# A change to a kernel

A Trainium2 kernel in raw Bass. Each change is traced through the code before it is run; then its result is given, and at the end why.

## The inputs

From the reference program:

~~~python
D_MODEL = 1024
BATCH = 1
SEQ = 256
DEPTH = 2
GRID_W = 64
CTX_LEN = 256
RET_HEADS = 4
RET_DK = 128
RET_DV = 256
RET_CHUNK = 128
RET_GAMMA_EXP0 = 5
NA_HEADS = 8
NA_DH = 64
NA_KH_MAX = 8
NA_KW = 16
FOU_GROUPS = 4
FOU_DG = 128
N_BRANCH = 3
D_FF = 2816
ROPE_BASE = 10000.0
LN_EPS = 1e-6
RET_QK_W = RET_HEADS * RET_DK
RET_V_W = RET_HEADS * RET_DV
NA_W = NA_HEADS * NA_DH
FOU_W = FOU_GROUPS * FOU_DG
SPLIT_SIZES = (RET_QK_W, RET_QK_W, RET_V_W, RET_V_W, NA_W, NA_W, NA_W, FOU_W, N_BRANCH * D_MODEL)
SPLIT_POINTS = tuple(sum(SPLIT_SIZES[:i + 1]) for i in range(len(SPLIT_SIZES) - 1))
D_IN = sum(SPLIT_SIZES)
DEEPNORM_ALPHA = (2 * DEPTH) ** 0.25
DEEPNORM_BETA = (8 * DEPTH) ** -0.25
kernel_name = 'hybrid_retention_natten_fnet_prefix_trunk'
~~~

The reference program's inputs, by name, type and shape:

~~~text
x: float32 [1, 256, 1024]
c: float32 [1, 1024]
ctx: float32 [1, 256, 1024]
c_ctx: float32 [1024]
ada_w: float32 [2, 1024, 9216]
ada_b: float32 [2, 9216]
ln_w: float32 [2, 3, 1024]
ln_b: float32 [2, 3, 1024]
ffa_w1: float32 [2, 1024, 2816]
ffa_w3: float32 [2, 1024, 2816]
ffa_w2: float32 [2, 2816, 1024]
mix_w_in: float32 [2, 1024, 8192]
ret_decay_logit: float32 [2, 2, 4]
ret_gn_w: float32 [2, 1024]
ret_gn_b: float32 [2, 1024]
ret_w_out: float32 [2, 1024, 1024]
na_rpb: float32 [2, 8, 15, 31]
na_w_out: float32 [2, 512, 1024]
fou_w_out: float32 [2, 512, 1024]
mix_w_o: float32 [2, 1024, 1024]
ffb_w1: float32 [2, 1024, 2816]
ffb_w3: float32 [2, 1024, 2816]
ffb_w2: float32 [2, 2816, 1024]
~~~

## The kernel

This version passes the check below. Parts that the changes do not touch are left out, as marked.

~~~python
import itertools
from contextlib import ExitStack
import concourse.bass as bass
from concourse import mybir
F32 = mybir.dt.float32
F32R = mybir.dt.float32r
ALU = mybir.AluOpType
ACT = mybir.ActivationFunctionType
AXX = mybir.AxisListType.X
P = 128
D = 1024
KD = D // P
SEQ = CTX = 256
TOK = SEQ + CTX
NT = TOK // P
LT = SEQ // P
DEPTH = 2
FF = 2816
# ... lines 19 to 24 stand in the diff
NH, DH = 8, 64
FG = 4
RPB_R, RPB_C = 15, 31
TAB = 128
EPS = 1e-6
ALPHA = float((2 * DEPTH) ** 0.25)
C_RQ, C_RK, C_RV, C_RG = 0, 512, 1024, 2048
C_NQ, C_NK, C_NV, C_FU, C_GT = 3072, 3584, 4096, 4608, 5120
RING = 4
TAIL = RING
UN = 1024
SUBS = 3 * DEPTH
AR = 2
HEAD = 7
FFN_ADA = (0,) * HEAD + (2, 2, 2, 2, 0) * 3 + (0,) * HEAD
GATE_STEP = (12, 12)
LAST_ADA = (1,) * KD + (0,) * (KF - KD)
N_FIRST = KD
def ffn_steps(i):
    if i == SUBS - 1:
        return [(p, 0, SEQ) for p in range(KF)]
    return ([(p, 0, SEQ) for p in range(HEAD)] + [(p, 0, TOK) for p in range(HEAD, KF)] +
            [(p, SEQ, TOK) for p in range(HEAD)])
SWAP_AT = (9, 10, 14, 15, 16, 17, 18, 19)
ROPE_AT = (10, 11, 15, 16, 17, 18, 19, 19)
def ret_steps(l):
    first = [(r, 0, SEQ) for r in (*range(KD), *range(12, 16), *range(8, 12))]
    return first + [(r, SEQ, TOK) for r in ((*range(KD), *range(12, 16)) if l < DEPTH - 1 else ())] + [(r, SEQ, TOK) for r in range(8, 12)]
def ret_slots(l):
    out, j = [], 0
    for n, (r, lo, hi) in enumerate(ret_steps(l)):
        out.append(("unit", n, r, lo, hi))
        for _ in range(ROPE_AT.count(n)):
            out.append(("rope", j, ret_steps(l)[KD + j][0] - KD))
            j += 1
    return out
def plan():
    at, u = {}, 0
    def put(name, n):
        nonlocal u
        at[name] = u
        u += n
    put("first", N_FIRST)
    for l in range(DEPTH):
# ... lines 69 to 73 left out
        put(("fu", l), 4)
# ... lines 75 to 82 left out
def trunk(nc, io, out):
# ... lines 84 to 86 left out
    with ctx:
        def sem(name):
            return ctx.enter_context(nc.semaphore(name))
        def sb(name, shape, dt=F32, scope=ctx):
            return scope.enter_context(nc.sbuf_tensor(name, shape, dt))
        ps = ctx.enter_context(nc.psum_tensor("ps", [P, 8, 512], F32))
# ... lines 93 to 118 left out
        hl = sb("hl", [P, KD, TOK], F32R)
        araw = sb("araw", [P, AR, D])
        acc = sb("acc", [P, 2, D])
        gateB = sb("gateB", [P, 2, D])
        gbias = sb("gbias", [P, D])
        crow = gbias[0:KD, 0:2 * P].rearrange("k (a p) -> k a p", a=2)
        class Scope(ExitStack):
            tag = ""
        with Scope() as s:
            lnw, lnb = sb("lnw", [P, D], scope=s), sb("lnb", [P, D], scope=s)
            tA, tB = sb("tA", [P, 2, D], scope=s), sb("tB", [P, 2, D], scope=s)
            adarow = tA[0:72, 1, 0:2 * P].rearrange("p (l c) -> p l c", l=DEPTH)
            pad = tA[0:NH * RPB_R, 0, 0:DEPTH * TAB].rearrange("p (l c) -> p l c", l=DEPTH)
        with Scope() as s:
            acch = sb("acch", [P, 2, D], F32R, scope=s)
            sb("before_accl", [P, 2, D], scope=s)
            accl = sb("accl", [P, 2, D], F32R, scope=s)
        with Scope() as s:
            rv = sb("rv", [P, NT, RH * DV], scope=s)
            dist = sb("dist", [P, 4, 2, SEQ], scope=s)
        with Scope() as s:
            fu = sb("fu", [P, FG, TOK], scope=s)
            fA = sb("fA", [P, 2, 2, 2 * P], scope=s)
            ft = sb("ft", [P, 2, SEQ], scope=s)
            fq = sb("fq", [P, 2, FN], scope=s)
        with Scope() as s:
            nk = sb("nk", [P, 4, TOK], scope=s)
            nv = sb("nv", [P, NT, NH, P], scope=s)
        with Scope() as s:
            oh = sb("oh", [P, KD, TOK], F32R, scope=s)
            sg = sb("sg", [P, 3, TOK], scope=s)
        sb("low", [P, 6, D])
        with Scope() as ffn:
            g = sb("g", [P, KF, TOK], scope=ffn)
            sgf = sb("sgf", [P, 2, TOK], scope=ffn)
            stage_f = (sb("stage_h_f", [P, TAIL, SEQ], F32R, scope=ffn), sb("stage_l_f", [P, TAIL, SEQ], F32R, scope=ffn))
        with Scope() as mix:
            rgz = sb("rgz", [P, KD, TOK], scope=mix)
            with Scope() as s:
                kq = sb("kq", [P, 8, TOK], scope=s)
                dec = sb("dec", [P, 2, 4, SEQ], scope=s)
                dec2 = sb("dec2", [P, 2, SEQ], scope=s)
# ... lines 161 to 167 stand in the diff
                wo_x = sb("wo_x", [P, RING, 2, UN], F32R, scope=s)
            fh = sb("fh", [P, FG, TOK], F32R, scope=mix)
            fl = sb("fl", [P, FG, TOK], F32R, scope=mix)
            with Scope() as s:
                nq = sb("nq", [P, NH, TOK], scope=s)
            ah = sb("ah", [P, FG, TOK], F32R, scope=mix)
            al = sb("al", [P, FG, TOK], F32R, scope=mix)
            with Scope() as s:
                bias = sb("bias", [P, 4, LT, SEQ], scope=s)
                prob = sb("prob", [P, 4, TOK], scope=s)
                probT = sb("probT", [P, 2, TOK], scope=s)
            with Scope() as s:
                ol = sb("ol", [P, KD, TOK], F32R, scope=s)
        tab = nc.dram_tensor("rpb_table", [DEPTH, NH, RPB_R, TAB], F32).ap()
        loaded = [sem(f"loaded{i}") for i in range(RING)]
        w_rounded, w_split, unit_done = sem("w_rounded"), sem("w_split"), sem("unit_done")
        c_in, ident_in, const_in, pad_zero, pad_in, tab_in, dist_in, dft_in, adab_in = [
            sem(n) for n in ("c_in", "ident_in", "const_in", "pad_zero", "pad_in", "tab_in", "dist_in", "dft_in", "adab_in")]
        x_in, ctx_in, tables_set, c_turned, c_sig, c_silu = [sem(n) for n in ("x_in", "ctx_in", "tables_set", "c_turned", "c_sig", "c_silu")]
        scale_copied, shift_turned, shift_taken, shift_ctx = [sem(n) for n in ("scale_copied", "shift_turned", "shift_taken", "shift_ctx")]
        lg_abs, lg_exp, lg_ready = sem("lg_abs"), sem("lg_exp"), sem("lg_ready")
        ada_loaded = [sem(f"ada_loaded{i}") for i in range(AR)]
        ada_step, adab_turned, adab_copied, adab_ready = [sem(n) for n in ("ada_step", "adab_turned", "adab_copied", "adab_ready")]
        acc_hi, acc_lo, mean_ready = sem("acc_hi"), sem("acc_lo"), sem("mean_ready")
        gbias_in, first_mm, ada_mm, mod_taken, gate_ready, mods_ready = [sem(n) for n in ("gbias_in", "first_mm", "ada_mm", "mod_taken", "gate_ready", "mods_ready")]
        y_tile, ln_in, post_stat, post_rstd, x_ready = [sem(n) for n in ("y_tile", "ln_in", "post_stat", "post_rstd", "x_ready")]
        pre_stat, pre_rstd, pre_norm, h_turned, h_mod, h_hi, h_lo = [
            sem(n) for n in ("pre_stat", "pre_rstd", "pre_norm", "h_turned", "h_mod", "h_hi", "h_lo")]
        k_hi, k_lo, h_mod_act = sem("k_hi"), sem("k_lo"), sem("h_mod_act")
        y_half, h_mod_vec, slot_free = sem("y_half"), sem("h_mod_vec"), sem("slot_free")
        ff_sig, ff_gate, ff_mul = sem("ff_sig"), sem("ff_gate"), sem("ff_mul")
        stage_hi, stage_lo = sem("stage_hi"), sem("stage_lo")
        in_copied, rv_copied, nv_copied = sem("in_copied"), sem("rv_copied"), sem("nv_copied")
        rg_sig, rg_silu = sem("rg_sig"), sem("rg_silu")
        rope_swapped, rope_done = sem("rope_swapped"), sem("rope_done")
# ... lines 203 to 209 stand in the diff
            sem(n) for n in ("n_score", "n_max", "n_exp", "n_norm", "n_turn", "n_turnc", "n_out", "n_hi", "n_lo")]
        o_hi, o_lo = sem("o_hi"), sem("o_lo")
        g_sig, g_sum = sem("g_sig"), sem("g_sum")
        dve_step, pool_step = sem("dve_step"), sem("pool_step")
        stored = sem("stored")
        def tiles(i):
            return NT if i < SUBS - 2 else LT
        def htiles(i):
            return NT if i < SUBS - 1 else LT
        def post0(i):
            return sum(tiles(j) for j in range(i))
        def pre0(i):
            return sum(htiles(j) for j in range(i))
        def both(i):
            return tiles(i) == NT
        VEC_TILES = [(0, 1), (2, 1), (5, 1)]
        EDGE = (0, SUBS - 1)
        K_HALF = KD // 2
        def edge_halves(i, t):
            return LT * EDGE.index(i) + t + 1
        def act_modulated(i, t):
            return sum((j, k) not in VEC_TILES for j in range(i + 1) for k in range(htiles(j)) if (j, k) <= (i, t))
        def vec_modulated(i, t):
            return VEC_TILES.index((i, t)) + 1
        def eps_vec(which, i, t):
            return (i >= SUBS - 2 and t < LT) if which == 0 else (i, t) in VEC_TILES
        def y_tiles(i):
            return i + (1 if i > 1 else 0)
        def wo_late(u):
            for l in range(DEPTH):
                j = u - AT["wo", l] - RING
                if 0 <= j < RING:
                    return j
            return None
        def w_home(u):
            j = wo_late(u)
            if j is None:
                return wh[:, u % RING], wl[:, u % RING]
            j = (j + 2) % RING
            return wo_x[:, j, 0], wo_x[:, j, 1]
        def w_free(u):
            j = wo_late(u)
# ... lines 252 to 284 left out
        f_items = [[(gr, s) for gr in range(FG) for s in range(2 if l < DEPTH - 1 else 1)] for l in range(DEPTH)]
        r0 = [0, len(r_items[0])]
        n0 = [0, len(n_items[0])]
        f0 = [0, len(f_items[0])]
# ... lines 289 to 328 left out
        def _(sp):
# ... lines 330 to 389 left out
            def mixer(l):
# ... lines 391 to 398 left out
                for j in range(4):
                    unit(AT["fu", l] + j, rows(win, C_FU + j * P, P))
# ... lines 401 to 441 left out
        def _(act):
            A = nc.scalar
            def rounded(u):
# ... lines 445 to 449 left out
                A.activation(w_home(u)[0], raw[:, s, :], ACT.Copy).then_inc(w_rounded, 1)
            def normalise(i, t):
# ... lines 452 to 454 left out
                A.activation(tB[:, t % 2], x[:, t], ACT.Identity, scale=mv[:, 1, t, 2:3],
                             bias=mv[:, 1, t, 3:4]).then_inc(pre_norm, 1)
            def modulated(i, t, ks):
# ... lines 458 to 464 left out
                for k in ks:
                    ins = A.activation(tB[:, t % 2, k * P:(k + 1) * P], y[:, k], ACT.Identity, scale=modT[:, i % 2, 1, k, s:s + 1],
# ... lines 467 to 473 left out
            def high_half(i, t, half, done):
                ks = slice(half * K_HALF, (half + 1) * K_HALF)
                A.activation(hh[:, ks, t * P:(t + 1) * P], tB[:, t % 2].rearrange("p (k n) -> p k n", k=KD)[:, ks],
                             ACT.Copy).then_inc(done, 1)
            def high(i, t):
                if (i, t) in VEC_TILES:
                    act.wait_ge(h_mod_vec, vec_modulated(i, t))
                A.activation(hh[:, :, t * P:(t + 1) * P], tB[:, t % 2].rearrange("p (k n) -> p k n", k=KD),
                             ACT.Copy).then_inc(h_hi, 1)
            def stage(i, u, src, n, q):
# ... lines 484 to 493 left out
                A.activation(sh_[:, q % slots(i)], src[:, k0, half * SEQ:(half + 1) * SEQ], ACT.Copy).then_inc(stage_hi, 1)
# ... lines 495 to 508 left out
            def begin(i, u):
# ... lines 510 to 513 left out
                if i == 0:
                    normalise(i, 0)
                    act.wait_ge(unit_done, N_FIRST)
                    A.copy(gateB[0:2, 0], ps[0:2, 0:2].rearrange("p a n -> p (a n)")).then_inc(scale_copied, 1)
# ... lines 518 to 551 left out
            def ffn(i):
                u, m = AT["w13", i], ff0(i)
                B, steps = in_banks(i), ffn_steps(i)
                for q, (p, lo, hi) in enumerate(steps):
# ... lines 556 to 563 left out
                    A.activation(sgf[:, j, lo:hi], ps[:, B[2 * j], lo:hi], ACT.Sigmoid).then_inc(ff_sig, 1)
# ... lines 565 to 568 left out
                    if q == GATE_STEP[i + 1 < SUBS] - 1:
                        if i == 0:
                            A.activation(meanr[:], mean256[:], ACT.Copy).then_inc(mean_ready, 1)
                        for st in range(streams(i)):
                            act.wait_ge(ada_step, ada_ops[ada0(i) + KD] - streams(i) + st + 1)
                            A.activation(acch[:, st], acc[:, st], ACT.Copy).then_inc(acc_hi, 1)
                    rounded(v + 5)
                down(i, AT["w2", i], g, KF)
            def tables(q):
# ... lines 578 to 589 left out
                elif q == HEAD + 7 + DEPTH:
                    act.wait_ge(tab_in, 16 * DEPTH)
                    act.wait_ge(const_in, 16 * N_CONST)
                    A.activation(small[:, 0], lgt[:], ACT.Abs).then_inc(lg_abs, 1)
                    act.wait_ge(lg_abs, 1)
                    A.activation(small[:, 1], small[:, 0], ACT.Exp, scale=-1.0).then_inc(lg_exp, 1)
            def decay(l, h):
# ... lines 597 to 600 left out
                A.activation(dec[:, h % 2, 0:2], dec[:, h % 2, 0:2], ACT.Exp)
                A.activation(dec2[:], dist[:, 2], ACT.Exp, scale=small[:, 5, f:f + 1])
                A.activation(dec[:, h % 2, 2:4], dist[:, 3], ACT.Exp, scale=small[:, 5, b:b + 1]).then_inc(dec_exp, 1)
            def retention(l):
# ... lines 605 to 608 left out
                for t, (h, s) in enumerate(items):
# ... lines 610 to 615 left out
                    A.activation(rq2[:, t % 2], y, ACT.Square).then_inc(r_sq, 1)
                    A.copy(kq[:, h::4, s * SEQ:(s + 1) * SEQ], y).then_inc(r_raw, 1)
            def attention(l, N):
                items, b = n_items[l], n0[l]
                per = len(items) // NH
                for t in range(len(items) + 5):
                    if 3 <= t < len(items) + 3:
# ... lines 623 to 628 left out
                        A.copy(o[:, :, ::-1] if items[v][1] == 0 else o, y).then_inc(n_turnc, 1)
                    if t < len(items):
# ... lines 631 to 634 left out
                        A.activation(prob[:, t % 4, 0:n], ps[:, SCORE_BANKS[t % 3], 0:n], ACT.Exp, bias=nmax[:, t % 3, 1:2],
# ... lines 636 to 638 left out
                    if t == len(items):
                        act.wait_ge(n_score, b + len(items))
                        A.copy(oh[:, 0:4, 0:N], rgz[:, 0:4, 0:N]).then_inc(o_hi, 1)
                    if t == len(items) + 4:
                        act.wait_ge(n_out, b + len(items))
                        for p in (4, 6):
                            A.copy(oh[:, p:p + 2, 0:N], rgz[:, p:p + 2, 0:N]).then_inc(o_hi, 1)
                    if t >= 5 and (t - 4) % (2 * per) == 0:
                        pr = (t - 4) // (2 * per) - 1
                        act.wait_ge(n_out, b + 2 * per * (pr + 1))
                        A.copy(ah[:, pr, 0:N], ps[:, 4 + pr % 2, 0:N]).then_inc(n_hi, 1)
            def rope_swap(l, j):
                n, quarter = KD + j, DK // 4
                t, to = kq[:, ret_steps(l)[n][0] - KD, 0:SEQ], rp[:, j % 2, j // 2]
                act.wait_ge(in_copied, 4 + in0[l] + n + 1)
                for a in range(4):
                    b = a ^ 1
                    ins = A.copy(to[a * quarter:(a + 1) * quarter], t[b * quarter:(b + 1) * quarter])
                ins.then_inc(rope_swapped, 1)
            def mixer(l):
                i, N = 3 * l + 1, mid(l)
                u = AT["ret_in", l]
                for j in range(RET[l]):
                    rounded(u + 4 + j)
                    if j in SWAP_AT:
                        rope_swap(l, SWAP_AT.index(j))
                    if j == 6:
                        normalise(i, 2)
                    if j == 7:
                        modulate(i, 2)
                    if j == 8:
                        normalise(i, 3)
                    if j == 12:
                        modulate(i, 3)
                act.wait_ge(h_lo, pre0(i + 1))
                act.dma_start(dist[:], io["k_dist"]).then_inc(dist_in, 16)
                act.dma_start(dft_d[:], io["k_dft_d"]).then_inc(dft_in, 16)
                act.dma_start(dft_n[:], io["k_dft_n"]).then_inc(dft_in, 16)
                for p in range(4):
                    act.wait_ge(in_copied, 4 + in0[l] + max(n for n, (r, a, b) in enumerate(ret_steps(l)) if r // 2 == p) + 1)
                    if p == 0:
                        act.wait_ge(rope_done, 8 * (l + 1))
                    if p >= 2:
                        act.wait_ge(rg_silu, 4 * l + p - 1)
                    A.activation(rp[:, p % 2].rearrange("p a n -> p (a n)").rearrange("p (a n) -> p a n", a=2)[:, :, 0:N],
                                 rgz[:, 2 * p:2 * p + 2, 0:N], ACT.Sigmoid).then_inc(rg_sig, 1)
                act.wait_ge(lg_ready, 1)
                decay(l, 0)
                u = AT["rv", l]
                for k in range(KD):
                    rounded(u + 4 + k)
                retention(l)
# ... lines 691 to 706 stand in the diff
                    load_bias(act, l, h)
                for j in range(8):
                    rounded(u + 4 + j)
                    if j >= 4:
                        act.wait_ge(unit_done, u + j + 1)
                        for a in range(2):
                            p0 = DH * a
                            o, y = (w[p0:p0 + DH].rearrange("p (r c) -> p r c", c=GRID_W) for w in (nq[:, 4 * a + j - 4, 0:N], ps[:, j - 4, 0:N]))
                            ins = A.activation(o[:, 0:ROWS, ::-1], y[:, 0:ROWS], ACT.Copy, scale=DH ** -0.5)
                            if N > SEQ:
                                ins = A.activation(o[:, ROWS:], y[:, ROWS:], ACT.Copy, scale=DH ** -0.5)
                        ins.then_inc(nq_copied, 1)
                u = AT["nv", l]
                for t in range(NT):
                    act.wait_ge(*((nv_tile, (NT - 1) * l + t + 1) if t < NT - 1 else (unit_done, u + 4)))
                    for a in range(2):
                        ins = A.copy(nv[:, t, a::2, DH * a:DH * a + DH],
                                     ps[:, t].rearrange("p (h n) -> p h n", h=NH)[:, a::2])
                    ins.then_inc(nv_copied, 1)
                attention(l, N)
                u = AT["merge", l]
                def gate(v, mm, w):
                    act.wait_ge(unit_done, v + 2 * w + 1)
                    act.wait_ge(g_sum, 40 * l + 5 * mm + 2 * w + 1)
                    A.activation(sg[:, w, 0:N], ps[:, (0 if mm else 7, 2, 5)[w], 0:N], ACT.Sigmoid).then_inc(g_sig, 1)
                for mm in range(KD):
                    v = u + 5 * mm
                    rounded(v + 4)
                    gate(v, mm, 0)
                    rounded(v + 5)
                    rounded(v + 6)
                    gate(v, mm, 1)
                    if mm == KD - 1:
                        act.wait_ge(unit_done, v + 4)
                        for q in range(TAIL):
                            stage(i, AT["wo", l], rgz, KD, q)
                    rounded(v + 7)
                    rounded(v + 8)
                    gate(v, mm, 2)
                down(i, AT["wo", l], rgz, KD)
            act.sem_inc(g_sig, 3)
            act.sem_inc(w_rounded, N_FIRST)
# ... lines 749 to 752 left out
            A.activation(c2s, ps[:, 5, 0:2 * KD].rearrange("p (a k) -> p a k", a=2), ACT.Sigmoid).then_inc(c_sig, 1)
# ... lines 754 to 768 left out
        def _(pool):
# ... lines 770 to 809 left out
            for l in range(DEPTH):
# ... lines 811 to 819 left out
                pool.wait_ge(f_lo, f0[l] + len(f_items[l]))
# ... lines 821 to 831 left out
        def _(dve):
# ... lines 833 to 868 left out
            def take_mods(s, w, bank, scale):
# ... lines 870 to 873 left out
                V.scalar_tensor_tensor(out=modT[:, s % 2, w, :, 0:ns], in0=y[:, :, 0:ns], scalar=scale, in1=b, op0=ALU.mult,
# ... lines 875 to 1262 left out
            def mixer(l):
# ... lines 1264 to 1268 left out
                        rope(l, slot[1], slot[2])
                        continue
                    _, n, r, lo, hi = slot
                    bank = B[n % 4]
                    if n == 0:
                        residual(i, 3)
                    if n == 2:
                        front(i, 2)
                    if n == 5:
                        front(i, 3)
                    if n == 10:
                        rest(i, 2)
                    if n == 14:
                        rest(i, 3)
                    split(u + n + 4)
                    dst = rgz[:, r, lo:hi] if r < KD else kq[:, r - KD, lo:hi]
                    dve.wait_ge(unit_done, u + n + 1)
                    V.tensor_copy(dst, ps[:, bank, lo:hi]).then_inc(in_copied, 1)
                for p in range(4):
                    dve.wait_ge(rg_sig, 4 * l + p + 1)
                    w = rgz[:, 2 * p:2 * p + 2, 0:N]
                    V.tensor_tensor(w, w, rp[:, p % 2].rearrange("p a n -> p (a n)").rearrange("p (a n) -> p a n", a=2)[:, :, 0:N],
                                    ALU.mult).then_inc(rg_silu, 1)
                decays(l)
                u = AT["rv", l]
                for k in range(KD - TAIL):
                    split(u + 4 + k)
                for t in range(NT):
                    if t == NT - 1:
                        probs(l, 0)
                    if t < NT - 1:
                        dve.wait_ge(rv_tile, (NT - 1) * l + t + 1)
                    else:
                        dve.wait_ge(unit_done, u + KD)
                    y = ps[:, 2 * t:2 * t + 2].rearrange("p a n -> p (a n)").rearrange("p (h n) -> p h n", h=RH)
                    m = vmean[:, t % 2]
                    link(V.tensor_reduce(m, y, AXX, ALU.add))
                    link(V.tensor_scalar(m, m, 1.0 / DV, None, ALU.mult))
                    V.tensor_tensor(rv[:, t].rearrange("p (h n) -> p h n", h=RH), y,
                                    m.unsqueeze(2).broadcast_to([P, RH, DV]), ALU.subtract).then_inc(rv_copied, 1)
                retention(l)
                for j in range(4):
                    split(AT["fu", l] + 4 + j)
                    copy_in(fu[:, j, 0:N], AT["fu", l] + j, j)
                for t in range(len(f_items[l]) + 2):
                    if t < len(f_items[l]):
# ... lines 1315 to 1321 stand in the diff
                        if v >= 2:
                            dve.wait_ge(f_lo, f0[l] + v - 1)
                        even, odd = ps[:, 6 + v % 2, 0:FN], fq[:, v % 2]
                        V.tensor_tensor(ft[:, v % 2, 0:FN], even, odd, ALU.add)
                        V.tensor_tensor(ft[:, v % 2, FN:SEQ], even[:, MIRROR], odd[:, MIRROR], ALU.subtract).then_inc(f_sum, 1)
                    if t >= 2:
                        gr, s = f_items[l][t - 2]
                        dve.wait_ge(f_hi, f0[l] + t - 1)
                        V.tensor_tensor(fl[:, gr, s * SEQ:(s + 1) * SEQ], ft[:, t % 2],
                                        f(fh[:, gr, s * SEQ:(s + 1) * SEQ]), ALU.subtract).then_inc(f_lo, 1)
                u = AT["na_in", l]
                for j in range(4):
                    split(u + j + 4)
                    copy_in(nk[:, j], u + j, j)
                    ada(i, j)
                if both(i):
                    for j in range(4):
                        split(u + 4 + j + 4)
                        ada(i, 4 + j)
                else:
                    for j in range(4):
                        split(u + 4 + j + 4)
                    for j in range(4):
                        ada(i, 4 + j)
                for st in range(streams(i)):
                    take_gates(i, st, (6 - 2 * st, 7 - 2 * st))
                for n in range(KD, MERGE_ADA):
                    ada(i, n)
                attention(l, N)
                u = AT["merge", l]
                for mm in range(KD):
                    v, q = u + 5 * mm, 5 + 40 * l + 5 * mm
                    z = rgz[:, mm, 0:N]
                    def gated(w, out, bank, uu):
                        dve.wait_ge(g_sig, 3 + 24 * l + 3 * mm + w + 1)
                        dve.wait_ge(unit_done, v + uu)
                        V.tensor_tensor(out, sg[:, w, 0:N], ps[:, bank, 0:N], ALU.mult).then_inc(g_sum, 1)
                    split(v + 4)
                    split(v + 5)
                    gated(0, z, 1, 2)
                    split(v + 6)
                    if mm == KD - 1:
# ... lines 1364 to 1396 left out
        def _(pe):
            T = nc.tensor
            def three(out, a, b, start, stop):
                T.matmul(out, a[0], b[0], start=start, stop=False)
                T.matmul(out, a[0], b[1], start=False, stop=False)
                return T.matmul(out, a[1], b[0], start=False, stop=stop)
            def ready(u):
                pe.wait_ge(w_split, u + 1)
            def keep_busy(bank, wide, narrow=0):
                for n in (512,) * wide + (256,) * narrow:
                    T.matmul(ps[:, bank, 0:n], ident[:], ident[:].unsqueeze(1).broadcast_to([P, n // P, P]), start=True, stop=True)
# ... lines 1408 to 1419 left out
            def edge_unit(i, u, bank, n):
# ... lines 1421 to 1423 left out
                for kt in range(KD):
# ... lines 1425 to 1427 left out
                    T.matmul(ps[:, bank, 0:n], w, hh[:, kt, 0:n], start=kt == 0, stop=False)
                    T.matmul(ps[:, bank, 0:n], w, hl[:, kt, 0:n], start=False, stop=False)
                ready(u)
                for kt in range(KD):
                    ins = T.matmul(ps[:, bank, 0:n], wl[:, s, kt * P:(kt + 1) * P], hh[:, kt, 0:n], start=False, stop=kt == KD - 1)
                ins.then_inc(unit_done, 1)
            def first(u):
                s = u % RING
                pe.wait_ge(loaded[s], 16 * (u // RING + 1))
                for h in range(2):
                    ins = T.matmul(ps[0:2, h, :], c2[:, :, u], raw[:, s, h * 512:(h + 1) * 512], start=u == 0, stop=u == KD - 1)
                ins.then_inc(unit_done, 1)
            def shift_turn(st):
# ... lines 1441 to 1443 left out
                for k in range(KD):
                    ins = T.transpose(ps[:, 6 + k // 4, (k % 4) * P:(k % 4 + 1) * P], acc[:, st, k * P:(k + 1) * P], ident[:])
                ins.then_inc(shift_turned, 1)
            def ada_gates(i, st, banks):
                pe.wait_ge(ada_step, ada_ops[ada0(i) + KD])
                for h in range(2):
                    T.matmul(ps[:, banks[h], :], mean256[:], acc[:, st, h * 512:(h + 1) * 512], start=True, stop=True).then_inc(ada_mm, 1)
            def split_gates(i, st, banks):
                pe.wait_ge(mean_ready, 1)
                pe.wait_ge(acc_lo, acc_splits(i) + st + 1)
                for h in range(2):
                    w = slice(h * 512, (h + 1) * 512)
                    T.matmul(ps[:, banks[h], :], meanr[:], acch[:, st, w], start=True, stop=False)
                    T.matmul(ps[:, banks[h], :], meanr[:], accl[:, st, w], start=False, stop=True).then_inc(ada_mm, 1)
            def ada_mods(i, w, bank):
                pe.wait_ge(ada_step, ada_ops[ada0(i) + (w + (2 if i >= 0 else 1)) * KD])
                for k in range(KD):
                    for st in range(htiles(i + 1) // LT):
                        c = 2 * (w * KD + k) + st
                        ins = T.matmul(ps[:, bank, c:c + 1], acc[:, st, k * P:(k + 1) * P], mean256[:, 0:1], start=True, stop=True)
                ins.then_inc(ada_mm, 1)
            def ada_turns(i, w):
                pe.wait_ge(ada_step, ada_ops[ada0(i) + (w + 2) * KD])
                for st in range(htiles(i + 1) // LT):
                    for k in range(KD):
                        ins = T.transpose(ps[:, free_bank(i, st) + k // 4, (k % 4) * P:(k % 4 + 1) * P], acc[:, st, k * P:(k + 1) * P], ident[:])
                ins.then_inc(ada_mm, 1)
            def mixer_turn(i, w, st):
# ... lines 1472 to 1476 left out
                for k in range(KD):
                    ins = T.transpose(ps[:, b0 + k // 4, (k % 4) * P:(k % 4 + 1) * P], acc[:, st, k * P:(k + 1) * P], ident[:])
                ins.then_inc(ada_mm, 1)
            def turn(i, t):
                b = h_bank(i, t)
                pe.wait_ge(pre_norm, pre0(i) + t + 1)
                for k in range(KD):
                    ins = T.transpose(ps[:, b + k // 4, (k % 4) * P:(k % 4 + 1) * P], tB[:, t % 2, k * P:(k + 1) * P], ident[:])
# ... lines 1485 to 1635 left out
            def ret_scores(l, t):
# ... lines 1637 to 1640 left out
                for j, kt in enumerate(range(NT) if s == 0 else range(LT, NT)):
                    ins = T.matmul(ps[:, 2 * (t % 2) + j // 2, (j % 2) * SEQ:(j % 2 + 1) * SEQ],
# ... lines 1643 to 1645 left out
            def retention(l):
                items, b = r_items[l], r0[l]
                def values(t):
# ... lines 1649 to 1653 left out
                    for a in range(2):
                        for j, kt in enumerate(kts):
# ... lines 1656 to 1658 left out
                            ins = T.matmul(ps[:, 4 + t % 2, a * SEQ:(a + 1) * SEQ], rv[:, kt, c:c + P], rp[:, t % 2, j],
                                           start=j == 0, stop=j == len(kts) - 1)
                    ins.then_inc(r_out, 1)
                def variance(t):
# ... lines 1663 to 1665 left out
                    for q in range(LT):
                        for a in range(2):
                            ins = T.matmul(ps[:, 6, q:q + 1], rq2[:, t % 2, a, q * P:(q + 1) * P], mean256[:, 0:1],
                                           start=a == 0, stop=a == 1)
                    ins.then_inc(r_var, 1)
                def spread(t):
# ... lines 1672 to 1674 left out
                    for q in range(LT):
                        ins = T.matmul(ps[:, 7, q * P:(q + 1) * P], rve[:, t % 4, q:q + 1].broadcast_to([P, P]), ident[:],
# ... lines 1677 to 1692 left out
                form_a(AT["fu", l], 0, (hh, hl), mid(l))
# ... lines 1694 to 1696 left out
                form_a(AT["fu", l] + 1, 1, (hh, hl), mid(l))
                spread(last)
            def attention(l):
                items, b = n_items[l], n0[l]
                per = len(items) // NH
                def scores(t):
# ... lines 1703 to 1706 left out
                    T.matmul(ps[:, SCORE_BANKS[t % 3], 0:key_n(items[t])], nq[:, q_slot(h), c:c + P],
                             nk[:, h // 2, s * SEQ:TOK], start=True, stop=True).then_inc(n_score, 1)
                def turned(t):
# ... lines 1710 to 1712 left out
                    for j in range(key_n(items[t]) // P):
                        w = slice(j * P, (j + 1) * P)
                        ins = T.transpose(ps[:, 2 + t % 2, w], prob[:, t % 4, w], ident[:])
                    ins.then_inc(n_turn, 1)
                def values(t):
# ... lines 1718 to 1724 left out
                    for j, kt in enumerate(kts):
                        ins = T.matmul(ps[:, 4 + pr % 2, c:c + P], nv[:, kt, h], probT[:, t % 2, j * P:(j + 1) * P],
# ... lines 1727 to 1735 left out
                    if t == len(items):
                        form_a(AT["merge", l], 7, (hh, hl), mid(l))
                    if t >= 4:
                        values(t - 4)
            def mixer(l):
                i, N, src = 3 * l + 1, mid(l), (hh, hl)
                c0 = in0[l] + 1
                def inputs(u, idx, n, j0=0):
                    for j in range(j0, 4):
                        pe.wait_ge(in_copied, c0 + idx + j)
                        form_a(u + j, j, src, n)
                u = AT["ret_in", l]
                B = in_banks(i)
                pe.wait_ge(h_lo, pre0(i) + LT)
                for n, (r, lo, hi) in enumerate(ret_steps(l)):
                    if n >= 4:
                        pe.wait_ge(in_copied, c0 + 3 + n - 3)
                    if n == X_UNITS:
                        pe.wait_ge(h_lo, pre0(i + 1))
                    form_a(u + n, B[n % 4], src, hi, n0=lo)
                    if n == 7:
                        turn(i, 2)
                    if n == 11:
                        turn(i, 3)
                def rv_banks(t):
                    if t in (0, 3):
                        pe.wait_ge(in_copied, c0 + 3 + RET[l])
                def nv_banks(t):
                    pe.wait_ge(nq_copied, 4 * l + t + 1)
                def first_scores():
                    pe.wait_ge(rv_copied, NT * l + 1)
                    pe.wait_ge(rope_done, 8 * (l + 1))
                    ret_scores(l, 0)
                token_form(AT["rv", l], KD, D, rv_tile, (1, 2, 0, 3), rv_banks, {NT - 2: first_scores})
                retention(l)
                for j in range(2, 4):
                    pe.wait_ge(in_copied, c0 + RET[l] + j)
                    form_a(AT["fu", l] + j, j, src, N)
                pe.wait_ge(r_fin, r0[l] + len(r_items[l]))
                for t in range(len(f_items[l]) + 1):
                    if t < len(f_items[l]):
                        gr, s = f_items[l][t]
# ... lines 1778 to 1788 stand in the diff
                        form_a(AT["na_in", l], 0, src, TOK)
# ... lines 1790 to 1795 stand in the diff
                            for a in range(2):
                                ins = T.matmul(ps[:, 6 + v % 2, part * FN:(part + 1) * FN], fA[:, v % 2, a, part * P:(part + 1) * P],
                                               dft_n[:, a, part, :], start=a == 0, stop=a == 1)
                        ins.then_inc(f_two, 1)
                u = AT["na_in", l]
                pe.wait_ge(in_copied, c0 + 3 + RET[l] + 4)
                inputs(u, RET[l] + 4, TOK, 1)
                inputs(u + 4, RET[l] + 8, N)
                pe.wait_ge(f_lo, f0[l] + len(f_items[l]))
                token_form(AT["nv", l], 4, 512, nv_tile, range(NT), nv_banks,
                           {1 + st: lambda st=st: ada_gates(i, st, (6 - 2 * st, 7 - 2 * st)) for st in range(streams(i))})
                pe.wait_ge(nv_copied, NT * (l + 1))
                pe.wait_ge(gate_ready, gate_halves(i + 1))
                attention(l)
                u = AT["merge", l]
                for mm in range(KD):
                    v, sgn, smn = u + 5 * mm, 24 * l + 3 * mm, 40 * l + 5 * mm
                    pe.wait_ge(g_sig, sgn + 1)
                    if mm:
                        form_a(v, 0, src, N)
                    pe.wait_ge(g_sum, smn + 1)
                    form_a(v + 1, 1, (oh, ol), N, src_at={0: (o_lo, 3 * l + 1), 4: (o_lo, 3 * l + 2), 6: (o_lo, 3 * l + 3)} if mm == 0 else {})
                    pe.wait_ge(g_sig, sgn + 2)
                    form_a(v + 2, 2, src, N)
                    if mm == 3:
                        mixer_turn(i, 0, 0)
                    pe.wait_ge(g_sum, smn + 4)
                    if mm == 0:
                        pe.wait_ge(n_lo, 4 * (l + 1))
                    form_a(v + 3, 3, (ah, al), N, kts=4, last=False)
                    form_a(v + 3, 4, (fh, fl), N, kts=4, row=4)
                    pe.wait_ge(g_sig, sgn + 3)
                    form_a(v + 4, 5, src, N)
                    if mm == 3 and htiles(i + 1) == NT:
                        mixer_turn(i, 0, 1)
                project(l)
            pe.wait_ge(ident_in, 16)
            pe.wait_ge(c_in, 32)
            for a in range(2):
                T.transpose(ps[:, 5, a * KD:(a + 1) * KD], crow[:, a], ident[0:KD, 0:KD]).then_inc(c_turned, 1)
            pe.wait_ge(c_silu, 1)
            for u in range(N_FIRST):
                first(u)
                if u == RING - 1:
                    pe.wait_ge(adab_in, 16 * DEPTH)
                    for l in range(DEPTH):
                        T.transpose(ps[:, 6, l * 72:(l + 1) * 72], adarow[:, l, :], ident[0:72, 0:72]).then_inc(adab_turned, 1)
                if u in (5, 6):
                    turn(0, u - 5)
            pe.wait_ge(adab_copied, 1)
            shift_turn(0)
            pe.wait_ge(scale_copied, 1)
            for k in range(KD):
                c = 2 * (KD + k)
                ins = T.transpose(ps[:, 0, c:c + 2], gateB[0:2, 0, k * P:(k + 1) * P], ident[0:2, 0:2])
            ins.then_inc(first_mm, 1)
            shift_turn(1)
            keep_busy(1, 5)
            pe.sem_inc(ada_mm, 1)
            pe.wait_ge(mods_ready, 2)
            for l in range(DEPTH):
                ffn(3 * l)
                mixer(l)
                ffn(3 * l + 2)
def constants():
    import numpy as np
    f32 = np.float32
    k = {"k_ident": np.eye(P, dtype=f32)}
    C, S = np.zeros((P, SEQ), f32), np.zeros((P, SEQ), f32)
    pos = np.arange(SEQ)
    q = DK // 4
    freq = (f32(10000.0) ** (-np.arange(q, dtype=f32) / f32(q))).astype(f32)
    for half, p in enumerate((pos // GRID_W, pos % GRID_W)):
        ang = p.astype(f32)[None, :] * freq[:, None]
        for a in range(2):
            rows = slice(half * 2 * q + a * q, half * 2 * q + (a + 1) * q)
            C[rows], S[rows] = np.cos(ang), np.sin(ang)
        S[half * 2 * q:half * 2 * q + q] *= -1
# ... lines 1874 to 1880 stand in the diff
    both = np.stack([np.cos(ang) * s, -np.sin(ang) * s], 1).astype(f32)
    k["k_dft_n"] = np.ascontiguousarray(both[:, :, 0:FN].reshape(2, P, 2, FN).transpose(1, 0, 2, 3))
    cq = GRID_W - 1 - np.arange(P) % GRID_W
    start = np.clip(cq - 8, 0, GRID_W - 16)
    ck = np.arange(GRID_W)
    inside = (ck[None] >= start[:, None]) & (ck[None] < start[:, None] + 16)
    k["k_wmask"] = np.where(inside, 0, -1e30).astype(f32)
    key = (np.arange(2)[None, :, None] * P + np.arange(P)[:, None, None]).astype(f32)
    qry = np.arange(SEQ, dtype=f32)[None, None, :]
    k["k_dist"] = np.ascontiguousarray(np.stack([np.maximum(qry - key, 0), np.maximum(key - qry, 0),
                                                 qry + CTX - key, SEQ - qry + key], 1).astype(f32))
    return k
_INS = ['x', 'c', 'ctx', 'c_ctx', 'ada_w', 'ada_b', 'ln_w', 'ln_b', 'ffa_w1', 'ffa_w3', 'ffa_w2', 'mix_w_in',
        'ret_decay_logit', 'ret_gn_w', 'ret_gn_b', 'ret_w_out', 'na_rpb', 'mix_w_o',
        'ffb_w1', 'ffb_w3', 'ffb_w2']
def kernel(**inputs):
    import numpy as np
    import concourse.bacc as bacc
    from concourse.bass_utils import run_bass_kernel_spmd
    nc = bacc.Bacc("TRN2", target_bir_lowering=False, num_devices=1, dynamic_dma_scratch_size=512)
    arrays, io = {}, {}
    both = [("na_fou_w_out", np.concatenate([inputs["na_w_out"], inputs["fou_w_out"]], axis=1))]
    for name, a in [(n, inputs[n]) for n in _INS] + both + list(constants().items()):
        a = np.ascontiguousarray(a)
        arrays[f"in_{name}"] = a
        io[name] = nc.dram_tensor(f"in_{name}", a.shape, mybir.dt.from_np(a.dtype), kind="ExternalInput").ap()
    out = nc.dram_tensor("out_0", (1, SEQ, D), F32, kind="ExternalOutput").ap()
    trunk(nc, io, out)
    r = run_bass_kernel_spmd(nc, [arrays], core_ids=[0])
    return r.results[0]["out_0"]
~~~

## The check

Each version is built for the chip and then run in the instruction-level simulator with its race detector on. The run must end, and the outputs must be finite and agree with the reference within bounds. A version can fail by a data race, a semaphore race, a deadlock, NaN or inf, wrong values, a read of memory that it has not written, or a refusal by the build. The simulator fills memory that was never written with NaN and refuses most reads of bytes that still belong to an earlier tile.

## Change 1, to the kernel above

~~~diff
--- before.py
+++ after.py
@@ -19,6 +19,7 @@
 KF = FF // P
 GRID_W = 64
 ROWS = SEQ // GRID_W
+FH = P // 2
 FN = SEQ // 2 + 1
 MIRROR = slice(FN - 2, 0, -1)
 RH, DK, DV = 4, 128, 256
@@ -161,7 +162,7 @@
                 rp = sb("rp", [P, 2, 4, SEQ], scope=s)
                 rq2 = sb("rq2", [P, 2, 2, SEQ], scope=s)
                 sb("before_dft", [P, 768], scope=s)
-                dft_d = sb("dft_d", [P, 2 * P], scope=s)
+                dft_d = sb("dft_d", [P, P], scope=s)
                 dft_n = sb("dft_n", [P, 2, 2, FN], scope=s)
             with Scope() as s:
                 stage_m = (sb("stage_h_m", [P, KD, SEQ], F32R, scope=s), sb("stage_l_m", [P, KD, SEQ], F32R, scope=s))
@@ -203,7 +204,7 @@
         dec_arg, dec_exp, dec_ready = sem("dec_arg"), sem("dec_exp"), sem("dec_ready")
         rv_tile, nv_tile, r_score, r_prob, r_out, r_sq, r_raw, r_var, r_vare, r_rstd, r_spread, r_taken, r_fin = [
             sem(n) for n in ("rv_tile", "nv_tile", "r_score", "r_prob", "r_out", "r_sq", "r_raw", "r_var", "r_vare", "r_rstd", "r_spread", "r_taken", "r_fin")]
-        f_one, f_onec, f_two, f_odd, f_sum, f_hi, f_lo = [sem(n) for n in ("f_one", "f_onec", "f_two", "f_odd", "f_sum", "f_hi", "f_lo")]
+        f_one, f_zero, f_onec, f_ones, f_two, f_odd, f_sum, f_hi, f_lo = [sem(n) for n in ("f_one", "f_zero", "f_onec", "f_ones", "f_two", "f_odd", "f_sum", "f_hi", "f_lo")]
         bias_in = [sem(f"bias_in{i}") for i in range(4)]
         bias_masked, nq_zero, nv_zero, nq_copied = [sem(n) for n in ("bias_masked", "nq_zero", "nv_zero", "nq_copied")]
         n_score, n_max, n_exp, n_norm, n_turn, n_turnc, n_out, n_hi, n_lo = [
@@ -691,16 +692,24 @@
                 u = AT["fu", l]
                 for j in range(4):
                     rounded(u + 4 + j)
-                for t in range(len(f_items[l]) + 1):
+                for t in range(len(f_items[l]) + 2):
                     if t < len(f_items[l]):
-                        act.wait_ge(f_two, f0[l] + t + 1)
+                        act.wait_ge(f_one, f0[l] + t + 1)
                         if t >= 2:
-                            act.wait_ge(f_sum, f0[l] + t - 1)
-                        A.copy(fq[:, t % 2], ps[:, 6 + t % 2, FN:2 * FN]).then_inc(f_odd, 1)
-                    if t >= 1:
-                        gr, s = f_items[l][t - 1]
-                        act.wait_ge(f_sum, f0[l] + t)
-                        A.copy(fh[:, gr, s * SEQ:(s + 1) * SEQ], ft[:, (t - 1) % 2]).then_inc(f_hi, 1)
+                            act.wait_ge(f_two, f0[l] + t - 1)
+                        y = ps[:, 4 + t % 2, 0:2 * P].rearrange("p (a n) -> p a n", a=2)
+                        A.copy(fA[:, t % 2, :, P + 1:P + FH], y[:, :, FH + 1:P])
+                        A.activation(fA[:, t % 2, :, P + FH + 1:2 * P], y[:, :, P - 1:FH:-1], ACT.Copy, scale=-1.0).then_inc(f_ones, 1)
+                    if 1 <= t < len(f_items[l]) + 1:
+                        v = t - 1
+                        act.wait_ge(f_two, f0[l] + v + 1)
+                        if v >= 2:
+                            act.wait_ge(f_sum, f0[l] + v - 1)
+                        A.copy(fq[:, v % 2], ps[:, 6 + v % 2, FN:2 * FN]).then_inc(f_odd, 1)
+                    if t >= 2:
+                        gr, s = f_items[l][t - 2]
+                        act.wait_ge(f_sum, f0[l] + t - 1)
+                        A.copy(fh[:, gr, s * SEQ:(s + 1) * SEQ], ft[:, t % 2]).then_inc(f_hi, 1)
                 u = AT["na_in", l]
                 act.wait_ge(r_fin, r0[l] + len(r_items[l]))
                 for h in range(4):
@@ -1315,7 +1324,11 @@
                         dve.wait_ge(f_one, f0[l] + t + 1)
                         if t >= 2:
                             dve.wait_ge(f_two, f0[l] + t - 1)
-                        V.tensor_copy(fA[:, t % 2], ps[:, 4 + t % 2].rearrange("p (a n) -> p a n", a=2)).then_inc(f_onec, 1)
+                        if t == 0:
+                            V.memset(fA[:, :, :, P:2 * P:FH], 0.0).then_inc(f_zero, 1)
+                        y = ps[:, 4 + t % 2, 0:2 * P].rearrange("p (a n) -> p a n", a=2)
+                        V.tensor_copy(fA[:, t % 2, :, 0:FH + 1], y[:, :, 0:FH + 1])
+                        V.tensor_copy(fA[:, t % 2, :, FH + 1:P], y[:, :, FH - 1:0:-1]).then_inc(f_onec, 1)
                     if 1 <= t < len(f_items[l]) + 1:
                         v = t - 1
                         dve.wait_ge(f_odd, f0[l] + v + 1)
@@ -1778,11 +1791,12 @@
                         pe.wait_ge(in_copied, c0 + 3 + RET[l] + gr + 1)
                         if t >= 2:
                             pe.wait_ge(f_onec, f0[l] + t - 1)
+                            pe.wait_ge(f_ones, f0[l] + t - 1)
                         else:
                             pe.wait_ge(dft_in, 32 * (l + 1))
                         for a in range(2):
                             c = s * SEQ + a * P
-                            ins = T.matmul(ps[:, 4 + t % 2, a * SEQ:(a + 1) * SEQ], fu[:, gr, c:c + P], dft_d[:], start=True, stop=True)
+                            ins = T.matmul(ps[:, 4 + t % 2, a * P:(a + 1) * P], fu[:, gr, c:c + P], dft_d[:], start=True, stop=True)
                         ins.then_inc(f_one, 1)
                     if t == 1:
                         pe.wait_ge(in_copied, c0 + 3 + RET[l] + 1)
@@ -1790,6 +1804,9 @@
                     if t >= 1:
                         v = t - 1
                         pe.wait_ge(f_onec, f0[l] + v + 1)
+                        pe.wait_ge(f_ones, f0[l] + v + 1)
+                        if v == 0:
+                            pe.wait_ge(f_zero, l + 1)
                         if v >= 2:
                             pe.wait_ge(f_sum, f0[l] + v - 1)
                         for part in range(2):
@@ -1874,7 +1891,7 @@
     k["k_rope_c"], k["k_rope_s"] = C, S
     d = np.arange(P)
     ang = 2 * np.pi * (np.outer(d, d) % P) / P
-    k["k_dft_d"] = np.concatenate([np.cos(ang), np.sin(ang)], 1).astype(f32)
+    k["k_dft_d"] = np.concatenate([np.cos(ang)[:, 0:FH + 1], np.sin(ang)[:, 1:FH]], 1).astype(f32)
     n = np.arange(SEQ)
     ang = 2 * np.pi * (np.outer(n, n) % SEQ) / SEQ
     s = 1 / np.sqrt(SEQ * P)
~~~

### Trace

1. Hunks, in diff order.
 - New constant `FH = P // 2` = 64.
 - `dft_d` shrinks from [P,256] to [P,128] f32, so `dft_n` starts 512 bytes earlier.
 - New semaphores `f_zero` and `f_ones`.
 - ACT loop: one more trip; ACT now writes the upper half of `fA` from PSUM banks 4/5, and the `fq` and `fh` work is re-indexed.
 - DVE: a memset of `fA` columns 128 and 192, then two copies into columns 0..127, the last incrementing `f_onec`.
 - PE: first-stage output is 128 columns per `a`; waits on `f_ones` and `f_zero` added.
 - Constant `k_dft_d` becomes 65 cosine and 63 sine columns.

2. Constant and shapes. `np.cos(ang)[:, 0:FH + 1]` has 65 columns and `np.sin(ang)[:, 1:FH]` has 63, in all 128, matching `dft_d` [P,128] and the DMA. One `a` of the product therefore holds C[0..64] at columns 0..64, and S[j] at column 64+j for j = 1..63. Both `a` fill columns 0..255 of the bank, which `ps[:, 4 + t % 2, 0:2 * P]` views as [P,2,128].

3. Does the expansion give the old 256 columns?
 - Cosine: `fA[..., 0:FH + 1]` takes C[0..64]. `fA[..., 65:128]` takes `y[:, :, 63:0:-1]`, 63 elements C[63]..C[1]; column 65 gets C[63] = C[128-65], and column 127 gets C[1].
 - Sine: `P + 1:P + FH` = 129..191 takes `y[65:128]` = S[1..63]. `P + FH + 1:2 * P` = 193..255 takes `y[:, :, 127:64:-1]` = S[63]..S[1], scaled by -1. Column 193 is S[65] = -S[63], and 255 is S[127] = -S[1].
 - Columns 128 and 192 are S[0] and S[64], both zero; `P:2*P:FH` names exactly these two.
 Every column is written once. The signs agree with the old table.

4. Operand legality. Reads of PSUM are f32 by ACT and DVE, writes go to SBUF; each instruction has one tensor input. Negative steps on the free dimension occur in unchanged lines (`even[:, MIRROR]`, `o[:, :, ::-1]`), and `ACT.Copy` with a float scale is used for `nq`. The memset pattern is partition plus 2x2x2 elements. All start at 4-byte multiples. PE gets stationary 128x128 and moving 128x128, within one bank.

5. Accumulation bits. Each first-stage matmul has `start=True, stop=True`. The Trainium skill's PSUM page says `first_mm` clears bits over the whole bank but not data, so `a=1` leaves `a=0`'s columns intact, and nothing later adds to them. The second stage is not altered.

6. Slots of `fA`. Trip t=0: ACT waits `f_one` >= f0+1 and writes slot 0; DVE does likewise. Trip t=2 rewrites slot 0: both wait `f_two` >= f0+1, which PE raises after item 0's second stage has read slot 0. Trip t=7 (layer 0, 8 items): `f_two` >= f0+6, so items 0..5 are read, and slot 1's last reader was item 5. Layer 1 with 4 items behaves the same at t=3 with f0=8.

7. Are the zeros in place before PE reads them? The memset covers both slots at t=0 and raises `f_zero` once per layer; PE waits `f_zero >= l + 1` at v=0, ahead of all second-stage reads. Rewriting per layer is needed because `rv` and `nv` share those bytes, and it is done per layer. Later copies touch 0..127, 129..191 and 193..255, so the zeros survive and the writers' bytes are disjoint.

8. Does ACT's new write meet an older tenant of the `fA` bytes? `fu` is 8 KiB, so `fA` lies at 8..12 KiB of its scope, over `rv` (0..16 KiB) and `tA`. PE waits `r_fin` for all items before the first `f_one`, and `in_copied` of a `fu` tile, which DVE raises after its printed mixer work. ACT inherits both through `f_one`; the `rv` matmuls precede it on PE, whose matmuls complete in order. Next tenant: Pool waits for the layer's last `f_lo`, which follows `f_sum`, `f_two` and therefore `f_ones`. DVE's `nk` write covers 0..8 KiB only.

9. PSUM banks 4/5 reuse. PE's item t>=2 overwrites bank 4+t%2 after `f_onec` and `f_ones` >= f0+t-1, so items up to t-2 are taken by both readers. `f_onec` sits on the second DVE copy and `f_ones` on the second ACT instruction; both queues are strict FIFO, and the DVE page says the next op starts only once the pipe empties. The first writes are therefore covered as far as these statements reach.

10. Can ACT and DVE meet on one bank? After the same `f_one`, both read bank 4+t%2 across all partitions, with nothing between them. The Trainium skill's PSUM page says ScalarE-read with VectorE-read on one bank and quadrant raises `PSUM_COLLISION` on the chip, even on disjoint columns. This is a real exposure on silicon. As a memory hazard, however, both accesses are reads and no value depends on their order. Whether the simulator's detector counts two reads of one bank as a conflict is not settled by the printed code. This remains the main doubt.

11. Banks 6/7, `fq`, `ft`. ACT at trip t handles v=t-1: `f_two` >= f0+v+1, and for v>=2 `f_sum` >= f0+v-1, so DVE has finished with `fq[v%2]` of item v-2. `fh` now uses item t-2 with `f_sum` >= f0+t-1, meaning items 0..t-2, and `ft[:, t % 2]` is the right parity. DVE overwrites that `ft` slot only after its own `f_lo` for it, which follows `f_hi`. The last trip t=9 in layer 0 handles item 7 only.

12. Deadlock question, middle trip t=3. PE: waits `f_onec`/`f_ones` for item 1, issues `f_one` 3, then waits both copies of item 2 and `f_sum` of item 0, and issues `f_two` 2. ACT: `f_one` 3, then `f_two` 2, then `f_odd` 2, then `f_sum` 1 from DVE's trip 2, then `f_hi` 1. DVE: `f_one` 3, copies, `f_odd` 2, `f_sum` 2, `f_hi` 1. ACT's wait for `f_sum` 1 needs only `f_odd` 1, raised on ACT's trip 2. At t=0 and t=1 no wait points forward either. At layer 0's end, t=8 skips the first part, PE's trip 8 issues `f_two` for item 7, and t=9 needs `f_sum` 8 from DVE's trip 8. The chain closes without a cycle.

13. Semaphore ownership: `f_ones` is raised only by ACT, once per item; `f_zero` only by DVE, once per layer; thresholds use f0 = 0 and 8 cumulatively. No mixed increments.

14. SBUF layout. `dft_d` keeps its start after `before_dft`, and `dft_n` moves into bytes the old `dft_d` held. The new range is a subset of the old one, so no new neighbour is touched, and the scope only shrinks. `dft_in` still reaches 32 per layer; PE waits it at t<2 before either table is read.

15. Weighing. Indices, zeros, slots, counts and tenancy all close. The riskiest new access is ACT's read of bank 4+t%2 beside DVE's read; its data safety is closed by `pe.wait_ge(f_ones, f0[l] + t - 1)` next to the `f_onec` wait. The only remaining route to failure is a detector that treats two unordered reads of one bank as a conflict. The forecast is a pass, with that reservation.

Verdict before the run: it passes the check (chance of passing: 74 in 100).

### Result

The version failed with a data race.

~~~text
PsumBankConflict: PSUM bank conflict (core 0): DVE READ(ps) and the earlier Activation READ(ps) both use PSUM bank 4, partitions 0-31, and nothing orders them: the earlier instruction is Activation instruction #389 and engine DVE is only synchronized with Activation instructions through #387.
Prior Instruction I-2467 : ACT Activation out=[dt.float32@fA_set+193:[[1024, 128], [256, 2], [1, 63]]] in=[dt.float32@ps_set+2175:[[4096, 128], [128, 2], [-1, 63]], 0, -1, 0] func=ActivationFunctionType.Copy  update:S[f_ones]++1
Current Instruction I-6736 : DVE TensorCopy out=[dt.float32@fA_set:[[1024, 128], [256, 2], [1, 65]]] in=[dt.float32@ps_set+2048:[[4096, 128], [128, 2], [1, 65]]] 
~~~

## Trying a fix

Step 10 found it: the message names bank 4, ACT's #389 (I-2467, raising `f_ones`) and DVE's 65-column copy I-6736. Both engines start on `f_one` alone. ACT should wait for `f_onec`, which covers both DVE reads and needs no ACT work of that trip.

~~~diff
--- before.py
+++ after.py
@@ -695,5 +695,5 @@
                 for t in range(len(f_items[l]) + 2):
                     if t < len(f_items[l]):
-                        act.wait_ge(f_one, f0[l] + t + 1)
+                        act.wait_ge(f_onec, f0[l] + t + 1)
                         if t >= 2:
                             act.wait_ge(f_two, f0[l] + t - 1)
~~~

DVE raises `f_onec` on its second copy, after waiting for `f_one`, so ACT's two reads follow both DVE reads and PE's writes. PE already waits for `f_ones` before refilling the bank. DVE's trip t needs `f_odd` only after raising `f_onec`, so no cycle appears. Banks 6 and 7 are ordered by `f_odd`. The remaining risk is a second fault hidden behind this one; space and counts are unchanged. Chance of passing: 88 in 100.

The patched version passed the check.

The run confirms that ordering ACT's two reads after DVE's two clears the conflict; the patched version was not run on a chip. The patch cures the fault and gives up the overlap of the two engines' reads of one item. `dve.wait_ge(f_one, f0[l] + t + 1)` is the other place where an order could stand. "Both engines start on `f_one` alone" holds for t < 2; later trips also wait for PE's `f_two`, which does not order the two readers either.

## Why change 1 failed

The rule is the Trainium skill's PSUM page: no two engines may access one bank × quadrant at once, reads against reads included. Before the change DVE alone copied the first-stage result in this loop. A run on a chip would be harmed if the reads overlap: the page measured ScalarE-read with VectorE-read raising `PSUM_COLLISION`, readers mostly getting wrong data. This kernel on a chip: not run.

The trace in hindsight. Step 10 found the place and then let it go. It called the pair "a real exposure on silicon", yet went on: "both accesses are reads and no value depends on their order". The same page says colliding readers mostly get wrong data, so the values can depend on whether the reads overlap. Its doubt about the checker's rule was fair, since the printed check names a data race without saying whether two reads of one bank count, but the page's rule was reason enough to weigh against the change.

Step 15 repeats the error: the `f_ones` wait on PE orders PE's overwrite after ACT's read, and says nothing about ACT against DVE. Step 9 reaches the right result for the same overwrite and proves no more; it leaves out that the DVE page calls the drain a start-to-start gap and not a data-visibility fence, and lets a next op that is not held start earlier. The patched version keeps those PE waits and adds the missing order between the two readers.

To carry over. When a change splits the evacuation of one PSUM bank between ScalarE and VectorE, look for an order between the two readers, by a direct wait or through other waits: a shared wait on the producer does not order them, and two engines' reads of one bank × quadrant collide when they overlap in time, even at disjoint columns.
